# A change to a kernel

A Trainium2 kernel in raw Bass. Each change is traced through the code before it is run; then its result is given, and at the end why.

## The inputs

From the reference program:

~~~python
D_MODEL = 1024
BATCH = 1
SEQ = 256
DEPTH = 1
CHUNK = 64
D_MIX = D_MODEL
GM_GROUPS = 8
GM_GROUP_DIM = 64
GM_WIDTH = GM_GROUPS * GM_GROUP_DIM
GM_BLOCK = 128
DN_HEADS = 4
DN_HEAD_DIM = 128
DN_WIDTH = DN_HEADS * DN_HEAD_DIM
DN_CONV = 4
D_IN = 2 * GM_WIDTH + 4 * DN_WIDTH + 2 * DN_HEADS
D_FF = 2816
EPS = 1e-6
MEM_LEN = 256
FFN_RES_WEIGHT = 0.5
CONV_A_WIDTH = D_MODEL
CONV_A_K = 3
SSM_D_INNER = 2 * D_MODEL
SSM_HEAD_DIM = 64
SSM_HEADS = SSM_D_INNER // SSM_HEAD_DIM
SSM_GROUPS = 4
SSM_STATE = 128
SSM_CONV_K = 4
SSM_CHUNK = 128
SSM_CONV_CH = SSM_D_INNER + 2 * SSM_GROUPS * SSM_STATE
XATTN_HEADS = 4
XATTN_HEAD_DIM = D_MODEL // XATTN_HEADS
XATTN_SCALE = 1.0 / math.sqrt(XATTN_HEAD_DIM)
IN_SIZES = (CONV_A_WIDTH, CONV_A_WIDTH, CONV_A_WIDTH,
            SSM_D_INNER, SSM_CONV_CH, SSM_HEADS,
            D_MODEL, D_MODEL)
D_IN_PROJ = sum(IN_SIZES)
IN_SPLITS = tuple(int(v) for v in np.cumsum(IN_SIZES)[:-1])
_drawn_inputs = setup_inputs
def setup_inputs(seed=0):
    out = dict(first_inputs(seed))
    for name, value in second_inputs(seed + 1).items():
        if name != "x":
            out[name + "_2"] = value
    return out
def setup_inputs(seed=0):
    import zlib
    import numpy as np
    out = dict(_drawn_inputs(seed))
    spreads = {}
    factors = {'gm_ln_g': 2.677,
     'gm_ln_b': 6.944,
     'ffn1_norm_2': 5.396,
     'mix_norm_2': 2.768,
     'ssm_conv_b_2': 4.702,
     'ssm_d_2': 64.0,
     'ssm_norm_2': 19.15,
     'xattn_norm_2': 8.0,
     'mem_norm_2': 8.0,
     'ffn2_norm_2': 21.521,
     'final_norm_2': 7.933}
    for name, (base, spread) in spreads.items():
        noise = np.random.default_rng([zlib.crc32(name.encode()), seed]).standard_normal(out[name].shape)
        drawn = base * np.exp(spread * noise) if base else spread * noise
        out[name] = __import__('jax').numpy.asarray(drawn.astype(out[name].dtype))
    for name, factor in factors.items():
        out[name] = (out[name] * factor).astype(out[name].dtype)
    return out
~~~

## The kernel

This version passes the check below. Parts that the changes do not touch are left out, as marked.

~~~python
from contextlib import ExitStack
import numpy as np
import concourse.bass as bass
from concourse import mybir
F32 = mybir.dt.float32
F32R = mybir.dt.float32r
BF16 = mybir.dt.bfloat16
ALU = mybir.AluOpType
ACT = mybir.ActivationFunctionType
P = 128
T = 256
NT = T // P
D = 1024
KD = D // P
# ... lines 15 to 28 left out
XH, XDH, MEM = 4, 256, 256
# ... lines 30 to 82 left out
def build(nc, w, out, row_scratch):
# ... lines 84 to 91 left out
    ident = sb("ident", [P, P])
# ... lines 93 to 136 left out
    def cell(name, n, shape, dt=F32, plus=0):
        return nc.alloc_sbuf_tensor_at(name, shape, dt, offset=scratch + n * CELL + plus)
# ... lines 139 to 148 left out
    work = nc.alloc_psum_tensor("work", [P, 4, 512], F32)
# ... lines 150 to 169 left out
    S = Signals(nc, ctx)
    block = ctx.enter_context(nc.Block())
    def wait(eng, s, value, it=None, per=0):
        eng.wait_ge(s, value if it is None else it * per + value)
# ... lines 174 to 180 left out
    def pair(q):
        return [acc[:, 2 * q + t, :] for t in range(NT)]
# ... lines 183 to 194 left out
    def split_hi_first(act, granule, kts, loaded, signal):
        act.wait_ge(loaded, 16)
        act.activation(first_piece(whi, granule, kts), first_piece(raw, granule, kts), ACT.Copy).then_inc(signal, 1)
# ... lines 198 to 201 left out
    def round_first(act, kt):
        act.activation(xT_hi[:, kt, :], x_first[:, kt, :], ACT.Copy, scale=gain[:, 0, kt:kt + 1]).then_inc(xhi_done, 1)
# ... lines 204 to 208 left out
    def split_hi(act, u, i, it=None):
# ... lines 210 to 213 left out
        act.activation(granule(whi, u, i), granule(raw, u, i), ACT.Copy).then_inc(hi_ready, 1)
# ... lines 215 to 219 left out
    def multiply(pe, u, i, xhi, xlo, banks, start, stop, it=None, after_k=None, k0=0):
        wait_lo(pe, u.g + i, it)
        hi, lo = granule(whi, u, i), granule(wlo, u, i)
        kts = u.granules[i]
        for j, kt in enumerate(kts):
            kt -= k0
            for t in range(NT):
                first, last = start and j == 0, stop and j == len(kts) - 1
                mm = triple(pe, banks[t][:, 0:u.n], xhi, xlo, kt, t, hi[:, j, :], lo[:, j, :], first, last)
            if after_k is not None and j in after_k:
                after_k[j]()
        mm.then_inc(gran_done, 1)
# ... lines 232 to 257 left out
    def transpose_x(pe, b, half):
# ... lines 259 to 263 left out
        for k in range(4):
            for t in range(NT):
                bank = work[:, 2 * half + k // 2, :]
                at = (k % 2) * T + t * P
                c = half * 512 + k * P
                tr = pe.transpose(bank[:, at:at + P], source[:, t, c:c + P], ident[:, :])
        tr.then_inc(xt_done, 1)
# ... lines 271 to 288 left out
    def round_xt(act, b, half):
        act.wait_ge(xt_done, 2 * (b - 1) + half + 1)
        for k in range(4):
            kt = 4 * half + k
            act.activation(xT_hi[:, kt, :], xt_tile(half, k), ACT.Copy,
                           scale=gain[:, b, kt:kt + 1]).then_inc(xhi_done, 1)
# ... lines 295 to 328 left out
    def rescale_x(act):
        for t in range(NT):
            act.activation(x[:, t, :], x_gained[:, t, :], ACT.Copy, scale=rstd_final[:, t:t + 1]).then_inc(x_rescaled, 1)
# ... lines 332 to 385 left out
    def ffn_hidden_t(pe, f, c, it=None):
# ... lines 387 to 390 left out
        bank = work[:, c % 2, :]
        for kt in range(2):
            for t in range(NT):
                tr = pe.transpose(bank[:, kt * T + t * P:kt * T + (t + 1) * P],
                                  hidden[:, c % 2, t, kt * P:(kt + 1) * P], ident[:, :])
        tr.then_inc(hidt_done, 1)
# ... lines 397 to 443 left out
    def ffn_scalar(act, f, next_units):
        b = FFN_NORM[f]
        def silu(c, it=None):
# ... lines 447 to 450 left out
            for t in range(NT):
                act.activation(gate_act[:, t, :], ffn_banks(f, c)[t][:, 0:CH], ACT.Silu,
                               scale=rstd[:, t:t + 1]).then_inc(silu_done, 1)
        def round_hidden(c, it=None):
# ... lines 455 to 457 left out
            act.activation(hid_hi[:, at, :].rearrange("p k t -> p (k t)"), work[:, c % 2, :],
                           ACT.Copy).then_inc(hidhi_done, 1)
# ... lines 460 to 662 left out
    def bank(n, k=1):
        return work[:, n, :] if k == 1 else work[:, n:n + k, :].rearrange("p a b -> p (a b)")
    def to_features(pe, src, n):
        for blk in range(4):
            for t in range(NT):
                tr = pe.transpose(work[:, n + blk // 2, (blk % 2) * T + t * P:(blk % 2) * T + (t + 1) * P],
                                  src[:, t, blk * P:(blk + 1) * P], ident[:, :])
        return tr
    def to_tokens(pe, src, n):
        for t in range(NT):
            for blk in range(4):
                tr = pe.transpose(work[:, n + t, blk * P:(blk + 1) * P], src[:, blk, t * P:(t + 1) * P],
# ... lines 675 to 679 left out
    def conv_first(act, n, dst, taps, weight):
        convs["act"] += 1
        for blk in range(4):
            act.activation(dst[:, blk, :], feature_block(n, blk), ACT.Copy,
                           scale=weight(blk, taps - 1)).then_inc(S["tap_ready"], 1)
# ... lines 685 to 719 left out
    def narrow_copy(act, n, count):
        act.wait_ge(S["narrow_product"], count)
        act.activation(narrow_sum[0:2 * n, :], work[0:2 * n, 3, :], ACT.Copy).then_inc(S["narrow_copied"], 1)
# ... lines 723 to 735 left out
    def level_products(pe, level, part):
        for t in range(NT):
# ... lines 738 to 754 left out
            elif level < LEVELS - 1:
                pe.wait_ge(S["inv_ready"], NT * level + t + 1)
                for h in range(H1):
                    tr = pe.transpose(work[:, 2 + t, h * P:(h + 1) * P], inv[:, n + h, :], ident[:, :])
                tr.then_inc(S["invT_product"], 1)
# ... lines 760 to 782 left out
    def m1_tensor(pe):
        at = {}
        def run(name, j, pre=None):
            if pre is not None:
                pre()
            u = units["m1." + name]
            for i in range(2):
                sides = {k: at[(name, i, k)] for k in range(4) if (name, i, k) in at}
                if name == "k":
                    pe.wait_ge(xlo_done, FIRST_XLO + 2 * B_MIX1 + i + 1)
                multiply(pe, u, i, xT_hi, xT_lo, m1_banks(j), i == 0, i == 1, None, sides)
# ... lines 794 to 825 left out
        def low_transposed():
            pe.wait_ge(S["low_ready"], NT)
            for n in range(S8):
                tr = pe.transpose(work[:, 2 + n // H1, (n % H1) * P:(n % H1 + 1) * P], low[:, n, :], ident[:, :])
            tr.then_inc(step("lowT_t"), 1)
# ... lines 831 to 928 left out
        run("v", 2, lambda: pe.wait_ge(S["acc_read"], 1))
        run("gv", 3, lambda: pe.wait_ge(S["acc_read"], 2))
        run("gu", 4, lambda: pe.wait_ge(S["acc_read"], 3))
        run("z", 5, lambda: pe.wait_ge(S["acc_read"], 4))
# ... lines 933 to 939 left out
        multiply(pe, ub, 0, yb_hi, yb_lo, pair(1), False, True, k0=4)
        multiply(pe, ub, 1, yb_hi, yb_lo, pair(0), False, True, None, {1: lambda: transpose_x(pe, B_FFN1, 0)}, k0=4)
    def m1_scalar(act):
        b = B_MIX1
        wt = lambda base: (lambda blk, tap: m1_conv[:, base + blk, tap:tap + 1])
        def evac(name, j, dst, func=ACT.Copy, signal=None):
            wait_unit_done(act, units["m1." + name])
            for t in range(NT):
                act.activation(dst[:, t, :], m1_banks(j)[t], func, scale=rstd[:, t:t + 1]).then_inc(signal, 1)
# ... lines 949 to 956 left out
        act.activation(ba_hi, ba_raw, ACT.Copy).then_inc(step("ba_rounded"), 1)
# ... lines 958 to 972 left out
        act.activation(tanh_b.rearrange(by_t, t=NT), ba[:, :, 0:H1], ACT.Tanh, scale=0.5).then_inc(step("tanh_ready"), 1)
# ... lines 974 to 976 left out
        alink(act.activation(abs_a, abs_a, ACT.Exp, scale=-1.0))
# ... lines 978 to 1002 left out
        for t in range(NT):
            if t == 1:
                act.wait_ge(S["lowT_read"], 1)
            act.activation(flat(lowT[:, H1 * t:H1 * t + H1, :]), bank(2 + t), ACT.Copy).then_inc(S["lowT_ready"], 1)
# ... lines 1007 to 1032 left out
        act.activation(v_new[:, 0, :], bank(2), ACT.Copy).then_inc(S["v_new_ready"], 1)
        act.wait_ge(*once("wT_product"))
        act.activation(minus_wT[:, :], bank(3), ACT.Copy, scale=-1.0).then_inc(S["state_ready"], 1)
        act.wait_ge(*once("state_product"))
        act.activation(state1[:, :], bank(2), ACT.Copy).then_inc(S["state_ready"], 1)
        split_hi(act, units["m1.out_a"], 1)
        act.wait_ge(*once("v_new1_product"))
        act.activation(v_new[:, 1, :], bank(2), ACT.Copy).then_inc(S["v_new_ready"], 1)
        act.wait_ge(*once("ya_t"))
        for j in range(2):
            act.activation(flat(ya_hi[:, 2 * j:2 * j + 2, :]), bank(j), ACT.Copy).then_inc(S["ya_rounded"], 1)
# ... lines 1044 to 1056 left out
        for j in range(2):
            act.activation(flat(yb_hi[:, 2 * j:2 * j + 2, :]), bank(j), ACT.Copy,
                           scale=dn_gain[:, :]).then_inc(S["yb_rounded"], 1)
# ... lines 1060 to 1065 left out
        act.dma_start(gfinal_row[:, :], w["r_final"][0:1, :].broadcast_to([P, D])).then_inc(final1_loaded, 16)
    def m1_vector(dve):
# ... lines 1068 to 1114 left out
        for t in range(NT):
            n = slice(H1 * t, H1 * t + H1)
# ... lines 1117 to 1140 left out
        eye = ident[:, :].rearrange("p (a b) -> p a b", a=1).broadcast_to([P, H1, P])
# ... lines 1142 to 1144 left out
        for t in range(NT):
            n = slice(H1 * t, H1 * t + H1)
            dlink(dve.tensor_tensor(inv[:, n, :], low[:, n, :], m0, ALU.mult))
        dwait(dve)
        for t in range(NT):
            n = slice(H1 * t, H1 * t + H1)
            dve.tensor_tensor(inv[:, n, :], eye, inv[:, n, :], ALU.subtract).then_inc(S["inv_ready"], 1)
        dve.wait_ge(*once("lowT_t"))
        for t in (1, 0):
            n = slice(H1 * t, H1 * t + H1)
# ... lines 1155 to 1160 left out
        for t in range(NT):
            n = slice(H1 * t, H1 * t + H1)
# ... lines 1163 to 1186 left out
        for t in range(NT):
            dve.tensor_tensor(v_beta[:, t, :].rearrange(heads, h=H1), bank(t).rearrange(heads, h=H1),
# ... lines 1189 to 1201 left out
        for t in range(NT):
            n = slice(H1 * t, H1 * t + H1)
            dve.tensor_tensor(flat(attnT[:, n, :]), flat(attnT[:, n, :]), bank(t), ALU.mult).then_inc(S["attnT_ready"], 1)
# ... lines 1205 to 1210 left out
        for t in range(NT):
            dve.tensor_tensor(gm_v[:, t, :].rearrange(groups, g=GM_G), bank(t).rearrange(groups, g=GM_G),
# ... lines 1213 to 1215 left out
        dve.tensor_copy(o1[:, 0, :], bank(3)).then_inc(S["o_raw"], 1)
        dve.wait_ge(S["o_products"], 2)
        dlink(dve.tensor_tensor(o_state[:, :].rearrange(heads, h=H1), bank(3).rearrange(heads, h=H1),
                                over_d(exp_g[:, H1:2 * H1]), ALU.mult))
        for j in range(2):
            dve.wait_ge(S["ya_rounded"], j + 1)
            dve.tensor_tensor(flat(ya_lo[:, 2 * j:2 * j + 2, :]), bank(j),
# ... lines 1223 to 1225 left out
        dve.tensor_tensor(o1[:, 1, :], o_state[:, :], bank(2), ALU.add).then_inc(S["o_raw"], 1)
# ... lines 1227 to 1229 left out
        for t in range(NT):
            for h in range(H1):
                n, c = H1 * t + h, slice(h * P, (h + 1) * P)
# ... lines 1233 to 1236 left out
        for j in range(2):
            dve.wait_ge(S["yb_rounded"], j + 1)
            dve.scalar_tensor_tensor(out=flat(yb_lo[:, 2 * j:2 * j + 2, :]), in0=bank(j), scalar=dn_gain[:, :],
# ... lines 1240 to 1242 left out
        residual_half(dve, B_FFN1, 0, units["m1.out_b"].g + 1, pair(1), 1.0)
        rest_xt(dve, B_FFN1, 0)
        residual_half(dve, B_FFN1, 1, units["m1.out_b"].g + 2, pair(0), 1.0)
# ... lines 1246 to 1324 left out
    HALF = 512
# ... lines 1326 to 1329 left out
    x_tok = [cell(f"x_tok{g}", 5 + g, [P, NT, HALF]) for g in range(SSM_G)]
    gate_a = cell("gate_a", 5, [P, NT, D])
    gate_b = cell("gate_b", 7, [P, NT, D])
    sum_rows = [cell(f"sum_rows{j}", 9 + 2 * j, [P, HPG, T]) for j in range(2)]
    mix = [cell(f"mix{t}", 13 + t, [P, HPG, P]) for t in range(NT)]
    yaT_hi = cell("yaT_hi", 15, [P, KD, T], F32R)
    yaT_lo = cell("yaT_lo", 17, [P, KD, T], F32R)
    mT_hi = cell("mT_hi", 15, [P, KD, T], F32R)
    mT_lo = cell("mT_lo", 17, [P, KD, T], F32R)
    conv_out = cell("conv_out", 19, [P, 4, T])
    cb = cell("cb", 20, [P, NT * SSM_G, P])
    x_end = cell("x_end", 21, [P, HALF])
    y_off = cell("y_off", 21, [P, HALF], plus=2048)
    dt_both = cell("dt_both", 21, [P, KD, 2, SSM_H], F32R)
    dt_hi, dt_lo = dt_both[:, :, 0, :], dt_both[:, :, 1, :]
    dt_raw = cell("dt_raw", 21, [P, KD, SSM_H], plus=2048)
    s2 = cell("s2", 22, [P, 16, NT * SSM_H])
    dx = cell("dx", 23, [P, NT, HALF])
# ... lines 1348 to 1356 left out
    M2 = ["B", "C", "x0", "x1", "x2", "x3", "c0", "v0", "b0", "c1", "v1", "b1", "z0", "z1", "z2", "z3",
          "ga0", "ga1", "gb0", "gb1", "oa0", "oa1", "os0", "os1", "mix0", "mix1",
          "k0a", "k0b", "k1a", "k1b", "q0a", "q0b", "q1a", "q1b", "v0x", "v1x"]
    FEATURE_GRANULES = M2[26:34]
    def m2_banks(name):
        return pair((M2.index(name) + 1) % 2)
    READ_BY_VECTOR = ["v0", "v1", "oa0", "oa1", "os0", "os1"] + FEATURE_GRANULES
# ... lines 1364 to 1373 left out
    def m2_loads(sp):
        for name, tile in (("B", 14), ("C", 15), ("x0", 10), ("x1", 11), ("x2", 12), ("x3", 13),
                           ("c0", 2), ("v0", 4), ("b0", 0), ("c1", 3), ("v1", 5), ("b1", 1),
# ... lines 1377 to 1393 left out
        for name, tile in (("v0", 0), ("v1", 1)):
# ... lines 1395 to 1401 left out
    def m2_tensor(pe):
        at = {}
        def run(name):
            u = units["m2." + name]
            await_banks(pe, name)
            for i in range(2):
                sides = {k: at[(name, i, k)] for k in range(4) if (name, i, k) in at}
                if name == "B":
                    pe.wait_ge(xlo_done, FIRST_XLO + 2 * B_MIX2 + i + 1)
                multiply(pe, u, i, xT_hi, xT_lo, m2_banks(name), i == 0, i == 1, None, sides)
        def features(name, slot, before, signal):
            def go():
                await_read(pe, name)
                for b in before:
                    pe.wait_ge(S[b[0]], b[1])
                to_features(pe, proj[:, slot, :, :], 0).then_inc(S[signal], 1)
            return go
        def B_tokens():
            pe.wait_ge(S["B_act"], 4)
            for g in range(SSM_G):
                tr = pe.transpose(work[:, 2, g * P:(g + 1) * P], B_feat[:, g, 0:P], ident[:, :])
            tr.then_inc(step("B_tok_t"), 1)
# ... lines 1424 to 1431 left out
        def cb_products():
# ... lines 1433 to 1435 left out
            for t in range(NT):
                tok = slice(t * P, (t + 1) * P)
# ... lines 1438 to 1441 left out
        def x_tokens(g):
            def go():
                pe.wait_ge(S["x_act"], 4 * (g + 1))
                if 0 < g < 3:
                    pe.wait_ge(S["x_tok_read"], 2 * g)
                elif g == 0:
                    pe.wait_ge(S["cb_ready"], NT)
                to_tokens(pe, conv_out, 2 if g < 3 else 0).then_inc(S["x_tok_t"], 1)
            return go
        def y_head(g, t):
            for h in range(HPG):
                c = slice(h * SSM_HD, (h + 1) * SSM_HD)
                mm = pe.matmul(work[:, 2, c], mix[t][:, h, :], x_tok[g][:, t, c], start=True, stop=True)
            return mm
        def group_a(g):
            def go():
                if g == 0:
                    pe.wait_ge(S["x_tok_read"], 6)
                else:
                    pe.wait_ge(S["y_ready"], 2 * g)
                pe.wait_ge(S["x_end_ready"], g + 1)
                pe.matmul(work[:, 3, :], B_tok0[:, g * P:(g + 1) * P], x_end[:, :], start=True,
                          stop=True).then_inc(S["state_done"], 1)
                pe.wait_ge(S["mix_ready"], 2 * g + 1)
                y_head(g, 0).then_inc(S["y_diag"], 1)
            return go
        def group_bc(g):
            def go():
                pe.wait_ge(S["state0_ready"], g + 1)
                pe.matmul(work[:, 3, :], C_feat[:, g, P:T], state0[:, :], start=True,
                          stop=True).then_inc(S["y_off_done"], 1)
                pe.wait_ge(S["mix_ready"], 2 * g + 2)
                pe.wait_ge(S["y_ready"], 2 * g + 1)
                y_head(g, 1).then_inc(S["y_diag"], 1)
            return go
        def y_features(g):
            def go():
                pe.wait_ge(S["y_scaled"], NT * (g + 1))
                if g == 0:
                    pe.wait_ge(S["ya_parts"], 2)
                else:
                    pe.wait_ge(S["y2_split"], 4 * g)
                to_features(pe, x_tok[g], 0).then_inc(S["y_t"], 1)
            return go
# ... lines 1486 to 1505 left out
        at[("v1", 0, 1)] = features("b0", 1, [("a_conv", 1)], "b_t")
        at[("b1", 1, 1)] = features("v1", 0, [("ya_parts", 1)], "cv_t")
# ... lines 1508 to 1510 left out
        run("B")
        narrow_tokens(pe, SSM_H, 2, fold[0:2 * SSM_H, 8:8 + SSM_H],
                      lambda t: work[:, 3, SSM_H * t:SSM_H * (t + 1)]).then_inc(step("dt_done"), 1)
        for name in M2[1:20]:
            run(name)
        for half in range(2):
            await_banks(pe, f"oa{half}")
            pe.wait_ge(S["ya_parts"], 2)
            for i in range(2):
                multiply(pe, units[f"m2.oa{half}"], i, yaT_hi, yaT_lo, m2_banks(f"oa{half}"), i == 0, i == 1)
        def m_features(half):
# ... lines 1522 to 1526 left out
            for blk in range(4):
                c = half * HALF + blk * P
                for t in range(NT):
                    tr = pe.transpose(work[:, blk // 2, (blk % 2) * T + t * P:(blk % 2) * T + (t + 1) * P],
                                      gate_a[:, t, c:c + P], ident[:, :])
            tr.then_inc(S["m_t"], 1)
        for half in range(2):
            await_banks(pe, f"os{half}")
            for j in range(2):
                for i in range(2):
# ... lines 1537 to 1539 left out
                    multiply(pe, units[f"m2.os{half}.{j}"], i, y2_hi[g], y2_lo[g], m2_banks(f"os{half}"),
# ... lines 1541 to 1543 left out
        for half in range(2):
            await_banks(pe, f"mix{half}")
            sides = {3: lambda: m_features(1)} if half == 0 else None
            multiply(pe, a, half, mT_hi, mT_lo, m2_banks(f"mix{half}"), True, False, None, sides)
        pe.wait_ge(S["m_split"], 4)
        multiply(pe, b, 0, mT_hi, mT_lo, m2_banks("mix0"), False, True)
        multiply(pe, b, 1, mT_hi, mT_lo, m2_banks("mix1"), False, True)
    def m2_scalar(act):
        b = B_MIX2
        def evac(name, dst, func=ACT.Copy, scale=None):
            wait_unit_done(act, units["m2." + name])
            for t in range(NT):
                act.activation(dst[:, t, :], m2_banks(name)[t], func,
                               scale=rstd[:, t:t + 1]).then_inc(S["act_read"], 1)
# ... lines 1558 to 1578 left out
        act.activation(dt_hi, dt_raw[:, :, :], ACT.Copy).then_inc(step("dt_rounded"), 1)
# ... lines 1580 to 1592 left out
        for t in range(NT):
            act.activation(dt_in[:, t * SSM_H:(t + 1) * SSM_H], work[:, 3, t * SSM_H:(t + 1) * SSM_H], ACT.Copy,
                           scale=rstd[:, t:t + 1]).then_inc(S["dt_scaled"], 1)
# ... lines 1596 to 1598 left out
        alink(act.activation(dt_abs, dt_abs, ACT.Exp, scale=-1.0))
# ... lines 1600 to 1608 left out
        act.activation(B_tok0[:, :], bank(2), ACT.Copy).then_inc(step("B_tok_ready"), 1)
# ... lines 1610 to 1613 left out
        act.activation(sums_T[:, :], work[0:SSM_H, 3, P:P + T], ACT.Copy).then_inc(S["dt_sums_read"], 1)
# ... lines 1615 to 1655 left out
        split("m2.v1", 0)
        group_state(act, 1)
        split("m2.v1", 1)
# ... lines 1659 to 1674 left out
        for g, nxt in enumerate(("z2", "z3", "ga0", "ga1")):
# ... lines 1676 to 1688 left out
            for t in range(NT):
                act.activation(x_tok[g][:, t, :], x_tok[g][:, t, :], ACT.Copy,
                               scale=g_r[:, NT * g + t:NT * g + t + 1]).then_inc(S["y_scaled"], 1)
        act.wait_ge(S["y_t"], 4)
        evac("ga0", gate_a[:, :, 0:HALF], ACT.Sigmoid)
# ... lines 1694 to 1696 left out
        evac("ga1", gate_a[:, :, HALF:D], ACT.Sigmoid)
        split("m2.gb1", 0)
        split("m2.gb1", 1)
        evac("gb0", gate_b[:, :, 0:HALF], ACT.Sigmoid)
        split("m2.oa0", 0)
        split("m2.oa0", 1)
        evac("gb1", gate_b[:, :, HALF:D], ACT.Sigmoid)
# ... lines 1704 to 1713 left out
        for half in range(2):
            for t in range(NT):
                square(act, mem[:, t, half * HALF:(half + 1) * HALF], mem_ss[:, 2 * t + half:2 * t + half + 1])
# ... lines 1717 to 1733 left out
        for t in range(NT):
            act.activation(mem_diag[:, t, :], ident[:, :], ACT.Copy,
                           scale=mem_r[:, t:t + 1]).then_inc(S["mem_diag_ready"], 1)
        split("xa.k0", 1)
        square_x(act, B_XA, 1)
    def group_tokens(act, g):
        act.wait_ge(S["x_tok_t"], g + 1)
        for t in range(NT):
            act.activation(x_tok[g][:, t, :], bank((2 if g < 3 else 0) + t),
                           ACT.Copy).then_inc(S["x_tok_read"], 1)
    def clips(act, g, t):
# ... lines 1745 to 1747 left out
        for h in range(HPG):
            n = t * SSM_H + g * HPG + h
            alink(act.activation(mix[t][:, h, :], sum_rows[g % 2][:, h, t * P:(t + 1) * P], ACT.Relu,
                                 scale=-1.0, bias=csum[:, n:n + 1]))
        await_own(act)
    def decays(act, g, t):
        if g:
            clips(act, g, t)
        act.activation(flat(mix[t]), flat(mix[t]), ACT.Exp, scale=-1.0).then_inc(S["decay2"], 1)
    def group_state(act, g):
        act.wait_ge(S["state_done"], g + 1)
        act.activation(state0[:, :], bank(3), ACT.Copy).then_inc(S["state0_ready"], 1)
    def ya_round(act, half):
        act.wait_ge(S["ya_made"], half + 1)
        act.activation(flat(yaT_hi[:, 4 * half:4 * half + 4, :]), flat(conv_out), ACT.Copy).then_inc(S["ya_rounded2"], 1)
    def y2_round(act, g):
        act.wait_ge(S["y_t"], g + 1)
        for blk in range(4):
            act.activation(y2_hi[g][:, blk, :], feature_block(0, blk), ACT.Copy,
                           scale=ssm_gain[:, 4 * g + blk:4 * g + blk + 1]).then_inc(S["y2_rounded"], 1)
    def m_round(act, half):
        act.wait_ge(S["m_t"], half + 1)
        for j in range(2):
            act.activation(flat(mT_hi[:, 4 * half + 2 * j:4 * half + 2 * j + 2, :]), bank(j),
                           ACT.Copy).then_inc(S["m_rounded"], 1)
    def mem_round(act, half):
        act.wait_ge(S["mem_raw_loaded"], 16)
        wait_unit_done(act, units["m2.os1.1"])
        for k in range(4):
            act.activation(memT_hi[:, 4 * half + k, :], mem_raw[:, 4 * half + k, :], ACT.Copy,
                           scale=mem_gain[:, 4 * half + k:4 * half + k + 1]).then_inc(S["mem_rounded"], 1)
    def m2_vector(dve):
# ... lines 1780 to 1800 left out
        for t in range(NT):
            c = slice(t * SSM_H, (t + 1) * SSM_H)
# ... lines 1803 to 1859 left out
        split("m2.v1")
        outputs_first(dve, 1)
        split("m2.v1", 1)
# ... lines 1863 to 1896 left out
        for half in range(2):
            wait_unit_done(dve, units[f"m2.oa{half}"])
            for t in range(NT):
                c = slice(half * HALF, (half + 1) * HALF)
# ... lines 1901 to 1908 left out
        for half in range(2):
            c = slice(half * HALF, (half + 1) * HALF)
# ... lines 1911 to 1936 left out
    def outputs_first(dve, g):
        dve.wait_ge(S["dx_ready"], g + 1)
        dve.wait_ge(S["y_diag"], 2 * g + 1)
        dve.tensor_tensor(x_tok[g][:, 0, :], bank(2), dx[:, 0, :], ALU.add).then_inc(S["y_ready"], 1)
    def outputs_second(dve, g):
# ... lines 1942 to 1944 left out
        dlink(dve.tensor_tensor(y_off[:, :].rearrange(per_head, h=HPG), bank(3).rearrange(per_head, h=HPG),
# ... lines 1946 to 1950 left out
        dve.tensor_tensor(x_tok[g][:, 1, :], bank(2), y_off[:, :], ALU.add).then_inc(S["y_ready"], 1)
# ... lines 1952 to 1960 left out
    def product_a(dve, half):
        dve.wait_ge(S["b_t"], half + 1)
        for j in range(2):
            c = conv_out[:, 2 * j:2 * j + 2, :]
            dlink(dve.tensor_tensor(flat(c), flat(c), bank(j), ALU.mult))
        dwait(dve)
        dve.sem_inc(S["ya_made"], 1)
    def rest_a(dve, half):
        dve.wait_ge(S["ya_rounded2"], half + 1)
        k = slice(4 * half, 4 * half + 4)
# ... lines 1971 to 1973 left out
        for blk in range(4):
# ... lines 1975 to 1980 left out
    def m_rest(dve, half):
        for j in range(2):
            dve.wait_ge(S["m_rounded"], 2 * half + j + 1)
            k = slice(4 * half + 2 * j, 4 * half + 2 * j + 2)
            dve.tensor_tensor(flat(mT_lo[:, k, :]), bank(j), flat(mT_hi[:, k, :]).bitcast(F32),
                              ALU.subtract).then_inc(S["m_split"], 1)
    def mem_rest(dve, half):
        for k in range(4):
            if k % 2 == 0:
                dve.wait_ge(S["mem_rounded"], 4 * half + k + 2)
            dve.scalar_tensor_tensor(out=memT_lo[:, 4 * half + k, :], in0=mem_raw[:, 4 * half + k, :],
                                     scalar=mem_gain[:, 4 * half + k:4 * half + k + 1],
                                     in1=memT_hi[:, 4 * half + k, :].bitcast(F32), op0=ALU.mult,
                                     op1=ALU.subtract).then_inc(S["mem_split"], 1)
    def m2_pool(pool):
# ... lines 1996 to 2018 left out
        for g, name in enumerate(("z2", "z3", "ga0", "ga1")):
            pool.wait_ge(S["y_squared"], g + 1)
            c = slice(NT * g, NT * (g + 1))
            plink(pool.tensor_scalar(g_r[:, c], g_ss[:, c], 1.0 / HALF, EPS, ALU.mult, ALU.add))
# ... lines 2023 to 2033 left out
        plink(pool.tensor_scalar(mem_r, mem_r, 1.0 / D, EPS, ALU.mult, ALU.add))
# ... lines 2035 to 2039 left out
        act.dma_start(sum_rows[g % 2][:, :, :], everywhere(row_scratch[g * HPG:(g + 1) * HPG, :], HPG)
                      ).then_inc(S[f"rows_loaded{g}"], 16)
    memT = cell("memT", 9, [P, KD, 2, MEM], F32R)
    memT_hi, memT_lo = memT[:, :, 0, :], memT[:, :, 1, :]
    mem_raw = cell("mem_raw", 21, [P, KD, MEM])
    mem_row = cell("mem_row", 13, [P, MEM])
    mem_diag = cell("mem_diag", 14, [P, NT, P])
    mem = cell("mem", 19, [P, NT, D])
    key_feat = cell("key_feat", 2, [P, KD, T])
    value = cell("value", 4, [P, NT, D])
# ... lines 2050 to 2056 stand in the diff
    row_max, minus_max, row_sum, inv_sum = (xs_small[:, j, :] for j in range(4))
    q_scale = xs_small[:, 4, 0:NT]
    SCALE = XDH ** -0.5
    def xa_tensor(pe):
        def run(unit, name, xhi, xlo, at, waits=(None, None)):
            await_banks(pe, name)
            for i in range(2):
                if waits[i]:
                    pe.wait_ge(*waits[i])
                multiply(pe, units["xa." + unit], i, xhi, xlo, m2_banks(name), i == 0, i == 1, None,
                         {k: at[(i, k)] for k in range(4) if (i, k) in at})
        def run_features(unit, xh, at):
            for i in range(2):
# ... lines 2070 to 2076 left out
                for kt in range(KD):
# ... lines 2078 to 2081 left out
                    for blk in range(2):
                        c = slice(blk * P, (blk + 1) * P)
                        both = xh[:, kt, :, :].rearrange("p a t -> p (a t)")
                        if kt < KD - 1:
                            pe.matmul(banks[blk], hi[:, kt, c], both, start=kt == 0, stop=False)
                        mm = pe.matmul(banks[blk][:, 0:T], lo[:, kt, c], xh[:, kt, 0, :], start=False, stop=False)
                        if kt == KD - 1:
# ... lines 2089 to 2097 left out
        def scores(hp):
            def go():
                pe.wait_ge(S["query_feat_ready"], 2 * (hp + 1))
                pe.wait_ge(S["key_feat_ready"], 2 * (hp + 1))
                if hp:
                    pe.wait_ge(S["probs_ready"], 4)
                for t in range(NT):
                    for h in range(2):
                        for k in range(2):
                            kt = 4 * hp + 2 * h + k
                            mm = pe.matmul(work[:, 2 + t, h * MEM:(h + 1) * MEM],
                                           query_feat[:, kt, t * P:(t + 1) * P], key_feat[:, kt, :],
                                           start=k == 0, stop=k == 1)
                mm.then_inc(S["scores2"], 1)
# ... lines 2112 to 2118 stand in the diff
            return go
        def weighted(hp):
# ... lines 2121 to 2149 stand in the diff
                if half:
                    pe.wait_ge(S["mem_row_read"], 1)
                transpose_x(pe, B_XA, half)
            return go
        run_features("k0", memT, {(0, 4): mem_rows, (0, 7): x_features(0), (1, 3): x_features(1)})
        run_features("k1", memT, {})
# ... lines 2156 to 2168 stand in the diff
    def xa_scalar(act):
        def split(name, i):
            split_hi(act, units["xa." + name], i)
        def evac(unit, name, dst, scale):
            wait_unit_done(act, units["xa." + unit])
            for t in range(NT):
                act.activation(dst[:, t, :], m2_banks(name)[t], ACT.Copy,
                               scale=scale[:, t:t + 1]).then_inc(S["act_read"], 1)
        def low_part(unit, i):
# ... lines 2178 to 2182 left out
            act.activation(proj[:, q, 0, :].rearrange("p (b t) -> p b t", b=2), acc[:, 2 * q:2 * q + 2, T:2 * T],
                           ACT.Copy).then_inc(S["low_parts"], 1)
        def features(signal, n, dst, at, ready):
            act.wait_ge(S[signal], n)
            for j in range(2):
                act.activation(flat(dst[:, at + 2 * j:at + 2 * j + 2, :]), bank(j), ACT.Copy).then_inc(S[ready], 1)
        def softmax(hp):
            act.wait_ge(S["max_ready"], hp + 1)
            for t in range(NT):
                for h in range(2):
                    n = 4 * hp + 2 * t + h
# ... lines 2194 to 2199 stand in the diff
        split("k1", 1)
        round_xt(act, B_XA, 1)
        low_part("k0", 1)
        split("q0", 0)
        low_part("k1", 0)
        split("q0", 1)
        low_part("k1", 1)
        split("q1", 0)
        low_part("q0", 0)
        split("q1", 1)
        low_part("q0", 1)
# ... lines 2211 to 2230 stand in the diff
        u = units["ffn3.up0"]
        split_hi(act, u, 0)
        square_x(act, B_FFN3, 0)
        round_xt(act, B_FFN3, 0)
# ... lines 2235 to 2254 stand in the diff
        def maxima(hp):
            if hp == 0:
                dve.wait_ge(rstd_ready, B_XA + 1)
                dlink(dve.tensor_scalar(q_scale, rstd[:, :], SCALE, None, ALU.mult))
            dve.wait_ge(S["scores2"], hp + 1)
            for t in range(NT):
                dlink(dve.tensor_reduce(row_max[:, 4 * hp + 2 * t:4 * hp + 2 * t + 2],
                                        work[:, 2 + t, :].rearrange("p (h m) -> p h m", h=2),
                                        mybir.AxisListType.X, ALU.max))
            dwait(dve)
            for t in range(NT):
                n = slice(4 * hp + 2 * t, 4 * hp + 2 * t + 2)
                dlink(dve.tensor_scalar(minus_max[:, n], row_max[:, n], q_scale[:, t:t + 1], -1.0, ALU.mult, ALU.mult))
            dwait(dve)
            dve.sem_inc(S["max_ready"], 1)
        def sums(hp):
            dve.wait_ge(S["probs_ready"], 4 * (hp + 1))
            n = slice(4 * hp, 4 * hp + 4)
            dve.reciprocal(inv_sum[:, n], row_sum[:, n]).then_inc(S["inv_sum_ready"], 1)
        def rest(hp):
# ... lines 2275 to 2281 stand in the diff
            q = (M2.index(unit + "ab"[i]) + 1) % 2
            dve.wait_ge(S["low_parts"], g + 1)
            low = proj[:, q, 0, :].rearrange(two, b=2)
            k = slice(4 * int(unit[1]) + 2 * i, 4 * int(unit[1]) + 2 * i + 2)
            if unit[0] == "q":
                dlink(dve.tensor_tensor(query_feat[:, k, :], acc[:, 2 * q:2 * q + 2, 0:T], low, ALU.add))
            else:
                dlink(dve.tensor_tensor(low, acc[:, 2 * q:2 * q + 2, 0:T], low, ALU.add))
            dwait(dve)
# ... lines 2291 to 2293 left out
            else:
                row = mem_row[:, :].rearrange("p (b m) -> p b m", b=1).broadcast_to([P, 2, MEM])
                dve.tensor_tensor(key_feat[:, k, :], low, row, ALU.mult).then_inc(S["key_feat_ready"], 1)
        dve.wait_ge(S["mem_row_done"], 1)
        dve.tensor_copy(mem_row[:, :], work[:, 3, 0:MEM]).then_inc(S["mem_row_read"], 1)
# ... lines 2299 to 2315 left out
        split("v1")
# ... lines 2317 to 2322 left out
        residual_half(dve, B_FFN3, 0, units["xa.o_b"].g + 1, pair(1), 1.0)
        split_lo(dve, units["ffn3.up0"], 0)
        rest_xt(dve, B_FFN3, 0)
        residual_half(dve, B_FFN3, 1, units["xa.o_b"].g + 2, pair(0), 1.0)
    def xa_pool(pool):
        for name in ("k1", "q0", "q1", "v0", "v1", "o_a", "o_b"):
# ... lines 2329 to 2341 left out
    def start_scalar(act):
# ... lines 2343 to 2345 left out
        act.dma_start(ident[:, :], w["c_ident"]).then_inc(ident_loaded, 16)
        act.wait_ge(half_const, 2)
        alink(act.activation(junk[:, 0:NT * H1], minus_half[:, :], ACT.Copy))
# ... lines 2349 to 2380 left out
    def load_x_first(eng, part, kts):
        c = slice(*kts)
# ... lines 2383 to 2387 left out
    def load_x(eng, half):
        c = slice(half * 512, (half + 1) * 512)
        eng.dma_start(x[:, :, c], w["x"][0, :, c].rearrange("(t p) d -> p t d", p=P)).then_inc(x_loaded[half], 16)
    out_tile = cell("out_tile", 14, [P, NT, D])
    FRONT, BACK = slice(0, 512), slice(512, D)
    BACK_BANKS = ffn_banks(3, NCH + 1)
    def finish_vector(dve):
# ... lines 2395 to 2401 left out
        def mean_square(t):
            dve.wait_ge(sq_done, 2 * B_OUT + 2 + t)
            dve.scalar_tensor_tensor(out=msg[:, t:t + 1], in0=ss[:, t, 1:2], scalar=1.0 / D, in1=ms[:, t:t + 1],
# ... lines 2405 to 2415 left out
        dlink(dve.tensor_scalar(ms[:, :], ss[:, :, 0], 1.0 / D, EPS, ALU.mult, ALU.add))
# ... lines 2417 to 2430 left out
    def finish_scalar(act):
# ... lines 2432 to 2437 left out
        for t in range(NT):
            act.wait_ge(rstd_ready, B_OUT + t + 1)
            alink(act.activation(out_tile[:, t, FRONT], out_tile[:, t, FRONT], ACT.Copy, scale=rstd[:, t:t + 1]))
# ... lines 2441 to 2516 left out
def ffn_up_tiles(gate, up):
    both = np.stack([m.reshape(KD, P, NCH, CH) for m in (gate, up)], axis=3)
    return both.transpose(2, 1, 0, 3, 4).reshape(NCH, P, KD * 2 * CH)
def layout(a):
    out = {"x": a["x"], "mem": a["mem_2"]}
    out["t_x"] = a["x"][0].T.reshape(KD, P, T).transpose(1, 0, 2)
# ... lines 2523 to 2531 left out
    out["p_ba"] = a["w_in"][0][:, 6 * 512:].reshape(KD, P, 8).transpose(1, 0, 2)
# ... lines 2533 to 2541 left out
    dt_at = 3 * D + 2 * SSM_IN + 2 * SSM_G * SSM_N
    out["t_m2_in"] = np.concatenate([tiles(w_in[:, :dt_at]), tiles(w_in[:, dt_at + SSM_H:])])
    out["p_dt"] = w_in[:, dt_at:dt_at + SSM_H].reshape(KD, P, SSM_H).transpose(1, 0, 2)
# ... lines 2545 to 2547 left out
    out["t_xa_k"] = tiles(a["w_kv_2"][0][:, :D], 256)
    out["t_xa_v"] = tiles(a["w_kv_2"][0][:, D:])
    out["t_xa_q"] = tiles(a["w_q_2"][0], 256)
    out["t_mem"] = a["mem_2"][0].T.reshape(KD, P, MEM).transpose(1, 0, 2)
    out["p_ssm_conv"] = a["ssm_conv_w_2"][0].reshape(SSM_CONV_K, 24, P).transpose(2, 1, 0)
    out["p_ssm_bias"] = by_partition(a["ssm_conv_b_2"][0])
    out["p_conv_a"] = a["conv_a_w_2"][0].reshape(CONV_A_K, KD, P).transpose(2, 1, 0)
# ... lines 2555 to 2559 left out
def kernel(**inputs):
# ... lines 2561 to 2568 left out
    out = nc.dram_tensor("out", (1, T, D), F32, kind="ExternalOutput").ap()
# ... lines 2570 to 2573 left out
~~~

## The check

Each version is built for the chip and then run in the instruction-level simulator with its race detector on. The run must end, and the outputs must be finite and agree with the reference within bounds. A version can fail by a data race, a semaphore race, a deadlock, NaN or inf, wrong values, a read of memory that it has not written, or a refusal by the build. The simulator fills memory that was never written with NaN and refuses most reads of bytes that still belong to an earlier tile.

## Change 1, to the kernel above

~~~diff
--- before.py
+++ after.py
@@ -2050,7 +2050,6 @@
     query_feat = cell("query_feat", 6, [P, KD, T])
     probs = cell("probs", 13, [P, 2, NT, 512])
     probs_T = cell("probs_T", 15, [P, 2, 4, T])
-    attn = cell("attn", 17, [P, NT, D])
     attn_both = cell("attn_both", 9, [P, KD, 2, T], F32R)
     attnT_hi, attnT_lo = attn_both[:, :, 0, :], attn_both[:, :, 1, :]
     xs_small = cell("xs_small", 23, [P, 8, 16])
@@ -2112,7 +2111,7 @@
             return go
         def probs_features(hp):
             def go():
-                pe.wait_ge(S["probs_ready"], 4 * (hp + 1))
+                pe.wait_ge(S["probs_scaled"], 4 * (hp + 1))
                 if hp:
                     pe.wait_ge(S["probs_T_ready"], 2)
                 to_features(pe, probs[:, hp, :, :], 0).then_inc(S["probs_t"], 1)
@@ -2121,29 +2120,14 @@
             def go():
                 pe.wait_ge(S["probs_T_ready"], 2 * (hp + 1))
                 await_read(pe, f"v{hp}x")
-                pe.wait_ge(S["attn_ready"], 4) if hp else pe.wait_ge(S["probs_ready"], 8)
-                for t in range(NT):
-                    for h in range(2):
+                pe.wait_ge(S["attn_split"], 2) if hp else pe.wait_ge(S["probs_ready"], 8)
+                for h in range(2):
+                    for blk in range(2):
+                        c = slice((2 * hp + h) * XDH + blk * P, (2 * hp + h) * XDH + (blk + 1) * P)
                         for m in range(NT):
-                            c = slice((2 * hp + h) * XDH, (2 * hp + h + 1) * XDH)
-                            mm = pe.matmul(work[:, 2 + t, h * XDH:(h + 1) * XDH],
-                                           probs_T[:, hp, 2 * h + m, t * P:(t + 1) * P], value[:, m, c],
-                                           start=m == 0, stop=m == NT - 1)
+                            mm = pe.matmul(work[:, 2 + h, blk * T:(blk + 1) * T], value[:, m, c],
+                                           probs_T[:, hp, 2 * h + m, :], start=m == 0, stop=m == NT - 1)
                 mm.then_inc(S["weighted"], 1)
-            return go
-        def attn_features(hp):
-            def go():
-                pe.wait_ge(S["attn_ready"], 4 * (hp + 1))
-                if hp:
-                    pe.wait_ge(S["attn_split"], 2)
-                else:
-                    pe.wait_ge(S["probs_T_ready"], 4)
-                for blk in range(4):
-                    c = hp * HALF + blk * P
-                    for t in range(NT):
-                        tr = pe.transpose(work[:, blk // 2, (blk % 2) * T + t * P:(blk % 2) * T + (t + 1) * P],
-                                          attn[:, t, c:c + P], ident[:, :])
-                tr.then_inc(S["attn_t"], 1)
             return go
         def x_features(half):
             def go():
@@ -2156,13 +2140,13 @@
         run_features("q0", xT, {})
         run_features("q1", xT, {(0, 3): scores(0)})
         run("v0", "v0x", memT_hi, memT_lo, {(0, 1): scores(1), (0, 3): probs_features(0), (1, 3): probs_features(1)})
-        run("v1", "v1x", memT_hi, memT_lo, {(0, 2): weighted(0), (1, 0): attn_features(0)})
+        run("v1", "v1x", memT_hi, memT_lo, {(0, 2): weighted(0)})
         a, b = units["xa.o_a"], units["xa.o_b"]
         pe.wait_ge(S["attn_split"], 2)
         await_read(pe, "v0x")
         multiply(pe, a, 0, attnT_hi, attnT_lo, pair(1), True, False, None, {2: weighted(1)})
         await_read(pe, "v1x")
-        multiply(pe, a, 1, attnT_hi, attnT_lo, pair(0), True, False, None, {1: attn_features(1)})
+        multiply(pe, a, 1, attnT_hi, attnT_lo, pair(0), True, False)
         pe.wait_ge(S["attn_split"], 4)
         multiply(pe, b, 0, attnT_hi, attnT_lo, pair(1), False, True)
         multiply(pe, b, 1, attnT_hi, attnT_lo, pair(0), False, True, None, {1: lambda: transpose_x(pe, B_FFN3, 0)})
@@ -2194,6 +2178,14 @@
                     act.activation(probs[:, hp, t, h * MEM:(h + 1) * MEM], work[:, 2 + t, h * MEM:(h + 1) * MEM],
                                    ACT.Exp, bias=minus_max[:, n:n + 1], scale=q_scale[:, t:t + 1],
                                    accum_out=row_sum[:, n:n + 1]).then_inc(S["probs_ready"], 1)
+        def normalise(hp):
+            act.wait_ge(S["inv_sum_ready"], hp + 1)
+            for t in range(NT):
+                for h in range(2):
+                    n = 4 * hp + 2 * t + h
+                    c = slice(h * MEM, (h + 1) * MEM)
+                    act.activation(probs[:, hp, t, c], probs[:, hp, t, c], ACT.Copy,
+                                   scale=inv_sum[:, n:n + 1]).then_inc(S["probs_scaled"], 1)
         split("k1", 0)
         round_xt(act, B_XA, 0)
         low_part("k0", 0)
@@ -2211,20 +2203,20 @@
         split("v0", 0)
         softmax(0)
         low_part("q1", 0)
+        normalise(0)
         split("v0", 1)
         low_part("q1", 1)
         split("v1", 0)
         softmax(1)
         features("probs_t", 1, probs_T[:, 0, :, :], 0, "probs_T_ready")
+        normalise(1)
         split("v1", 1)
         evac("v0", "v0x", value[:, :, 0:HALF], mem_r)
         features("probs_t", 2, probs_T[:, 1, :, :], 0, "probs_T_ready")
         split("o_a", 0)
         split("o_a", 1)
-        attn_scale(act, 0)
         attn_round(act, 0)
         evac("v1", "v1x", value[:, :, HALF:D], mem_r)
-        attn_scale(act, 1)
         split("o_b", 0)
         attn_round(act, 1)
         split("o_b", 1)
@@ -2235,20 +2227,11 @@
         split_hi(act, u, 1)
         square_x(act, B_FFN3, 1)
         act.dma_start(gfinal2_row[:, :], w["r_final"][1:2, :].broadcast_to([P, D])).then_inc(S["final_row"], 16)
-    def attn_scale(act, hp):
+    def attn_round(act, hp):
         act.wait_ge(S["weighted"], hp + 1)
-        act.wait_ge(S["inv_sum_ready"], hp + 1)
-        for t in range(NT):
-            for h in range(2):
-                n = 4 * hp + 2 * t + h
-                c = (2 * hp + h) * XDH
-                act.activation(attn[:, t, c:c + XDH], work[:, 2 + t, h * XDH:(h + 1) * XDH], ACT.Copy,
-                               scale=inv_sum[:, n:n + 1]).then_inc(S["attn_ready"], 1)
-    def attn_round(act, hp):
-        act.wait_ge(S["attn_t"], hp + 1)
         for j in range(2):
             act.activation(attnT_hi[:, 4 * hp + 2 * j:4 * hp + 2 * j + 2, :],
-                           bank(j).rearrange("p (k t) -> p k t", k=2), ACT.Copy).then_inc(S["attn_rounded"], 1)
+                           bank(2 + j).rearrange("p (k t) -> p k t", k=2), ACT.Copy).then_inc(S["attn_rounded"], 1)
     def xa_vector(dve):
         def split(name):
             split_lo(dve, units["xa." + name], 0)
@@ -2275,7 +2258,7 @@
             for j in range(2):
                 dve.wait_ge(S["attn_rounded"], 2 * hp + j + 1)
                 k = slice(4 * hp + 2 * j, 4 * hp + 2 * j + 2)
-                dve.tensor_tensor(attnT_lo[:, k, :], bank(j).rearrange("p (k t) -> p k t", k=2),
+                dve.tensor_tensor(attnT_lo[:, k, :], bank(2 + j).rearrange("p (k t) -> p k t", k=2),
                                   attnT_hi[:, k, :].bitcast(F32), ALU.subtract).then_inc(S["attn_split"], 1)
         def joined(unit, i):
             g, two = 2 * ("k0", "k1", "q0", "q1").index(unit) + i, "p (b t) -> p b t"
~~~

### Trace

1. The diff, hunk by hunk.
 - `attn` (cells 17-18) is removed.
 - `probs_features` waits on a new semaphore `probs_scaled` instead of `probs_ready`.
 - `weighted` swaps operands: `value` is stationary and `probs_T` moving. Its output is feature-major in banks 2 and 3, and for hp=1 it waits `attn_split` 2.
 - `attn_features` and its two call sites are removed.
 - `normalise(hp)` is new on ScalarE, in place on `probs`. It is called after `low_part("q1", 0)` and after the first `features`.
 - `attn_scale` is removed. `attn_round` waits `weighted` and reads `bank(2 + j)`.
 - `rest` reads `bank(2 + j)`.

2. Shapes and indices. `to_features` puts `probs[:, hp, t, blk*P..]` at bank blk//2, column (blk%2)*256+t*128, and `features` copies it to `probs_T[:, hp, blk, :]`. With 512 = h*256+m*128, blk = 2h+m.
 - The product `value[:, m, c]` transposed times `probs_T[:, hp, 2*h+m, :]` contracts 128 memory rows and gives [128 features, 256 tokens], 256 fp32 columns inside one bank.
 - For hp=0, h=0, blk=0 it is bank 2, columns 0:256, features 0:128. For hp=0, h=1, blk=1 it is bank 3, columns 256:512, features 384:512. For hp=1, h=1, blk=1 it is features 896:1024.
 - `attn_round` sends `bank(2+j)` to kt 4hp+2j and 4hp+2j+1, which equals 4hp+2h+blk. The layout agrees.

3. Does the second `start` in a bank spoil the first group? The order is blk outside m: both m products of blk 0 finish before blk 1 starts. The Trainium skill's PSUM page says `first_mm` clears bits over the bank, not data, so the finished sum stays. The groups never interleave.

4. Scaling. Softmax and `normalise` both use n = 4hp+2t+h, with column c = h*256. The scale is per token, on partitions, before the transpose. Dividing the probabilities by their sum before the weighted product equals dividing afterwards.

5. Is the in-place read of `probs` ordered after the Exp on the same engine? `normalise` waits `inv_sum_ready` hp+1. Its producer `sums` waits `probs_ready` 4(hp+1), which is all four Exps complete. That chain covers both `probs` and `row_sum`. `probs_scaled` counts 4 then 8, from ScalarE only, and PE transposes only after that.

6. PSUM banks 2 and 3. `scores(1)` writes them. `maxima(1)` reads them before `max_ready` 2, and softmax(1) reads them before `probs_ready` 8. `weighted(0)` waits 8.
 - `attn_round(0)` reads bank 2, then 3. `rest(0)` reads bank 2 after `attn_rounded` 1, while ScalarE is on bank 3, and bank 3 after 2.
 - `weighted(1)` waits `attn_split` 2, so all those reads are finished. The half-1 readers end at `attn_split` 4, awaited before `multiply(pe, b, 0, ...)`.

7. Banks 0 and 1. `attn_features(0)` had waited `probs_T_ready` 4 before rewriting them. The next writer is now `transpose_x(pe, B_FFN3, 0)`. On the same queue, `weighted(1)` has already waited `probs_T_ready` 4, so the ScalarE copies are done.

8. SBUF overlap. Cell size is 4096 bytes ([P, 2, 512] fp32). `attn_both` and `memT` both fill cells 9-12 with the same kt layout. `attn_round(0)` writes kt 0-3. The old version waited `attn_t` 1, issued at v1 granule 1, j=0, after granule 0's reads of `memT`. Now `weighted` 1 comes at (0, 2), before granule 0's kt=3 product. Does ScalarE overwrite kt 3 while PE still needs it?

9. ScalarE runs `split("o_a", 0)` and `split("o_a", 1)` before `attn_round(0)`. The slot wait of `split_hi` is in omitted lines 210-213. Its depth can be bounded.
 - Number the granules from k0.0 = 0: v0 is 8 and 9, v1 is 10 and 11, o_a is 12 and 13.
 - Two slots would make split 13 await granule 11. In the old code granule 11 held `attn_features(0)`, which waited for `attn_scale(0)` placed behind split 13, a cycle. Hence there are at least three slots.
 - The call order fits exactly three: split k1.1 (3) follows `low_part("k0", 0)` (0); split q0.0 (4) follows `low_part("k0", 1)` (1); split v0.1 (9) follows low part 6; split v1.0 (10) follows low part 7.
 - With three slots, split 13 waits `gran_done` for granule 10, which is v1 granule 0. That orders `attn_round(0)` after kt 3. With four the overlap would be open. The depth is inferred, not printed.

10. Half 1: `attn_round(1)` writes kt 4-7 after `weighted` 2, inside o_a granule 0, so all v1 reads precede it. `rest` follows `attn_rounded`.

11. Can the new waits form a cycle?
 - v0 (0,3) needs `probs_scaled` 4. `normalise(0)` needs `inv_sum_ready` 1, with softmax(0) earlier on the queue.
 - v0 (0,1) needs `query_feat_ready` 4, which follows low part q1.1, after `normalise(0)`. `normalise(0)` needs nothing from v0.
 - v0 (1,3) needs `probs_scaled` 8. `normalise(1)` follows `features("probs_t", 1, ...)`, fed at (0,3). `evac("v0", ...)` comes later and is not needed there.
 - `weighted(0)` needs `evac("v0", ...)`, reachable once v0 is done.
 - `weighted(1)` needs `evac("v1", ...)`, which stands after `attn_round(0)`, itself fed by `weighted(0)`.

12. The VectorE calls of `sums` are in omitted lines 2299-2322. If `sums(1)` stood behind a VectorE step that needs ScalarE work placed after `normalise(1)`, it would hang. Likewise `sums(0)` must stand before any VectorE step that needs ScalarE work placed after `normalise(0)`. The printed lines do not show either position, so the risk stays open without evidence for it.

13. Removed waits. `attn_ready` guarded bank reads and `attn`; both are gone or replaced by `attn_split`. `value` keeps `await_read` for v0x and v1x. Fp32 ACTIVATE from SBUF to SBUF with a [P, 1] scale is legal. How `Signals` makes `probs_scaled` is not printed, though names such as `rows_loaded{g}` are formed freely.

14. Weighing. Layout, scaling, banks and counts close on printed lines. The riskiest new access is the `attnT_hi` write over `memT` kt 3. It is closed by `split("o_a", 1)` ahead of `attn_round(0)`, given the three-slot rotation the call order points to. The second risk is the unseen place of `sums`. No printed line yields a failure, so the forecast is a pass, with a data race or a hang as the alternatives.

Verdict before the run: it passes the check (chance of passing: 73 in 100).

### Result

The version failed with a data race.

~~~text
RaceCondition: Single-core race (core 0)
WRITE(attn_both_172) without proper synchronization with prior op READ(memT_162) which is PE instruction #5241, but this WRITE is only synchronized with PE instructions through #5239.
Prior Instruction I-9652 :  PE Matmult out=[dt.float32@acc_set:[[2048, 128], [1, 512]]] in=[dt.float32r@wlo_84_set+1536:[[8192, 128], [1, 512]], dt.float32r@memT_162_set+1536:[[4096, 128], [1, 128]]] start_tensor_calc=False stop_tensor_calc=False tile_size=(128, 128) tile_position=(0, 0) 
Current Instruction I-2231 : ACT Activation out=[dt.float32r@attn_both_172_set+1024:[[4096, 128], [512, 2], [1, 256]]] in=[dt.float32@work_set+1536:[[2048, 128], [1, 512]], 0, 1, 0] func=ActivationFunctionType.Copy  update:S[attn_rounded]++1
~~~

## Trying a fix

Steps 8 and 9 found this overlap and assumed three slots. The message's wlo row of 8192 elements holds four granules, so ACT's write to attn_both+1024 is synchronized only through PE #5239, before #5241 reads memT+1536, kt 3. weighted(0) must follow that product.

~~~diff
--- before.py
+++ after.py
@@ -2141,5 +2141,5 @@
         run_features("q1", xT, {(0, 3): scores(0)})
         run("v0", "v0x", memT_hi, memT_lo, {(0, 1): scores(1), (0, 3): probs_features(0), (1, 3): probs_features(1)})
-        run("v1", "v1x", memT_hi, memT_lo, {(0, 2): weighted(0)})
+        run("v1", "v1x", memT_hi, memT_lo, {(0, 3): weighted(0)})
         a, b = units["xa.o_a"], units["xa.o_b"]
         pe.wait_ge(S["attn_split"], 2)
~~~

At (0, 3) both token tiles of kt 3 precede weighted(0) in the PE queue, so its increment covers every read of memT kt 0-3 before attn_round(0) and rest(0) write there. Granule 1 reads only kt 4-7, and weighted(1) follows it. No count changes, and no operand of granule 0 depends on weighted(0). ScalarE reached attn_round(0), so both normalise calls ran. The remaining risk is a later fault in unseen VectorE or FFN3 lines. Chance of passing: 88 in 100.

The patched version passed the check.

The run confirms that `weighted(0)` at `(0, 3)` ends the race and that no second fault was hidden; the patched version was not run on a chip. The patch cures the fault: the increment now follows the last read of `memT` kt 3. `weighted(0)` and the kt 3 products share the PE queue, so the patch only swaps their order there and gives up the overlap of `attn_round(0)` and `rest(0)` with those products. That granule 1 reads kt 4-7 rests on left-out granule bounds. The slot wait of `split_hi` is left out as well, so the depth of four is read from the `wlo` row in the message; the patch does not depend on it.

## Why change 1 failed

The Trainium skill's overview says that engines run in parallel unless a semaphore orders them. In the passing kernel `attn_round` waited `attn_t`, signalled at `(1, 0)`, after all of granule 0. Removing `attn_features` removed that cover. So a chip could feed attention values into the value product. Whether its timing does so is not run.

The trace in hindsight. Step 8 asked the right question with the right kt. Step 9 closed it wrongly: "The call order fits exactly three". Split 4 after low part 1, or split 9 after low part 6, is just as legal with four slots; call order gives no upper bound on the depth. With four, split 13 waits for granule 9, not 10, and leaves v1's kt 3 open, as step 9 itself said.

Before the run, the printed lines already showed the overlap, the `{(0, 2): weighted(0)}` placement and a single wait, `weighted`. No printed line ordered the kt 3 read. Step 14 then rested the pass on an inferred depth. Step 12's possible hang did not appear: the patched version, with the same call order on ScalarE and VectorE, passed.

To carry over. When a removed block carried a signal that also protected an overlaid buffer, compare where the replacement signal fires in the reader's queue with the last read of the old data, and count any other wait that the writer has passed. Do not let a slot depth guessed from call order stand in for that wait.
